# A change to a kernel

A Trainium2 kernel in Tile. Each change is traced through the code before it is run; then its result is given, and at the end why.

## The inputs

From the reference program:

~~~python
D_MODEL = 1024
BATCH = 1
SEQ = 1024
DEPTH = 1
HEAD_DIM = 64
D_ATTN = D_MODEL // 2
D_RWKV = D_MODEL - D_ATTN
D_MIX = D_ATTN + D_RWKV
N_ATTN_HEADS = D_ATTN // HEAD_DIM
N_RWKV_HEADS = D_RWKV // HEAD_DIM
DILATED_BRANCHES = ((128, 1), (512, 4), (2048, 16))
Q_BLOCK = 128
LORA_DECAY = 32
LORA_AAA = 32
LORA_MV = 32
LORA_GATE = 96
D_FF = 4 * D_MODEL
NORM_EPS = 1e-6
GN_EPS = 64e-5
N_SHIFT = 3 * D_RWKV + LORA_DECAY + LORA_AAA + LORA_GATE
N_COLS_FIRST = 3 * D_ATTN + N_SHIFT
N_COLS_REST = N_COLS_FIRST + LORA_MV
kernel_name = "hybrid_dilated_attn_rwkv7_sandwich"
_drawn_inputs = setup_inputs
def setup_inputs(seed: int = 0) -> dict:
    key = jax.random.key(seed)
    ks = iter(jax.random.split(key, 40))
    f32 = jnp.float32
    nrm = lambda shape, scale: jax.random.normal(next(ks), shape, f32) * scale
    gain = lambda shape: 1.0 + nrm(shape, 0.05)
    L1 = DEPTH - 1
    return {
        "x": nrm((BATCH, SEQ, D_MODEL), 1.0),
        "norm_mix_pre": gain((DEPTH, D_MODEL)),
        "norm_mix_post": gain((DEPTH, D_MODEL)),
        "norm_ffn_pre": gain((DEPTH, D_MODEL)),
        "norm_ffn_post": gain((DEPTH, D_MODEL)),
        "w_in_first": nrm((D_MODEL, N_COLS_FIRST), D_MODEL ** -0.5),
        "w_in_rest": nrm((L1, D_MODEL, N_COLS_REST), D_MODEL ** -0.5),
        "mu_shift": jax.random.uniform(next(ks), (DEPTH, N_SHIFT), f32),
        "mu_shift_mv": jax.random.uniform(next(ks), (L1, LORA_MV), f32),
        "attn_out_gain": gain((DEPTH, D_ATTN)),
        "decay_w0": jax.random.uniform(next(ks), (DEPTH, D_RWKV), f32, -5.0, 0.0),
        "decay_up": nrm((DEPTH, LORA_DECAY, D_RWKV), 0.5 * LORA_DECAY ** -0.5),
        "aaa_a0": nrm((DEPTH, D_RWKV), 0.1),
        "aaa_up": nrm((DEPTH, LORA_AAA, D_RWKV), 0.5 * LORA_AAA ** -0.5),
        "mv_v0": nrm((L1, D_RWKV), 0.5),
        "mv_up": nrm((L1, LORA_MV, D_RWKV), 0.5 * LORA_MV ** -0.5),
        "gate_up": nrm((DEPTH, LORA_GATE, D_RWKV), LORA_GATE ** -0.5),
        "k_k": 0.85 + nrm((DEPTH, D_RWKV), 0.1),
        "k_a": 1.0 + nrm((DEPTH, D_RWKV), 0.1),
        "r_k": nrm((DEPTH, N_RWKV_HEADS, HEAD_DIM), 0.1),
        "gn_w": gain((DEPTH, D_RWKV)),
        "gn_b": nrm((DEPTH, D_RWKV), 0.02),
        "w_out": nrm((DEPTH, D_MIX, D_MODEL), D_MIX ** -0.5),
        "w_ffn_up": nrm((DEPTH, D_MODEL, D_FF), D_MODEL ** -0.5),
        "w_ffn_down": nrm((DEPTH, D_FF, D_MODEL), D_FF ** -0.5),
    }
def setup_inputs(seed=0):
    import zlib
    import numpy as np
    out = dict(_drawn_inputs(seed))
    spreads = {}
    factors = {'decay_up': 5.252, 'aaa_a0': 3.836, 'gn_w': 3.302, 'gn_b': 8.0}
    for name, (base, spread) in spreads.items():
        noise = np.random.default_rng([zlib.crc32(name.encode()), seed]).standard_normal(out[name].shape)
        drawn = base * np.exp(spread * noise) if base else spread * noise
        out[name] = __import__('jax').numpy.asarray(drawn.astype(out[name].dtype))
    for name, factor in factors.items():
        out[name] = (out[name] * factor).astype(out[name].dtype)
    return out
~~~

## The kernel

This version passes the check below. Parts that the changes do not touch are left out, as marked.

~~~python
import math
import numpy as np
import concourse.bass as bass
import concourse.tile as tile
from concourse import mybir
F32 = mybir.dt.float32
F32R = mybir.dt.float32r
I32 = mybir.dt.int32
AF = mybir.ActivationFunctionType
OP = mybir.AluOpType
AX = mybir.AxisListType
PSUM = bass.MemoryType.PSUM
DRAM = bass.MemoryType.DRAM
P = 128
S = 1024
D = 1024
KB = D // P
NH = 8
DH = 64
CH = 64
DFF = 4 * D
NORM_EPS = 1e-6
GN_EPS = 64e-5
# ... lines 24 to 30 stand in the diff
PC_W0, PC_A0, PC_KK, PC_KA, PC_RK, PC_N = 34, 38, 42, 46, 50, 54
CC_ID, CC_BONE, CC_MASK, CC_MK32, CC_MN, CC_N = 0, 128, 130, 258, 322, 386
def hybrid_kernel(tc, x, par, cst, strip, win, wup_lora, gup, gnwb, grow, wout, wup, wdown, out, dbg=None):
    nc = tc.nc
    PE, V, A, G = nc.tensor, nc.vector, nc.scalar, nc.gpsimd
    dbg = dbg or {}
    def mm(o, lhsT, rhs, start=True, stop=True):
        return PE.matmul(o, lhsT, rhs, start=start, stop=stop, skip_group_check=True)
    def mm3(o, lh, ll, rh, rl, start, stop):
        mm(o, lh, rh, start, False)
        mm(o, ll, rh, False, False)
        mm(o, lh, rl, False, stop)
    with (
        tc.tile_pool(name="const", bufs=1) as cp,
        tc.tile_pool(name="stage", bufs=2) as stg,
        tc.tile_pool(name="small", bufs=2) as sm,
        tc.tile_pool(name="psum", bufs=2, space=PSUM) as ps,
        tc.tile_pool(name="dram", bufs=1, space=DRAM) as dp,
    ):
        c = cp.tile([P, CC_N], F32, name="cst")
        pr = cp.tile([P, PC_N], F32, name="par")
        ident = c[:, CC_ID:CC_ID + 128]
        bone = c[:, CC_BONE:CC_BONE + 2]
        mask = c[:, CC_MASK:CC_MASK + 128].rearrange("p (a t) -> p a t", a=2)
        def rsqrt(y, xin, n, nm, tg=""):
            p = xin.shape[0]
            ti = sm.tile([P, 16], I32, name=f"rsi_{nm}", tag="rsi" + tg)[:p, :n]
            m = sm.tile([P, 16], F32, name=f"rsm_{nm}", tag="rsm" + tg)[:p, :n]
            V.tensor_scalar(ti, xin.bitcast(I32), 1, None, op0=OP.logical_shift_right)
            V.tensor_scalar(y.bitcast(I32), ti, -1, MAGIC, op0=OP.mult, op1=OP.add)
            for _ in range(3):
                V.tensor_tensor(m, y, y, OP.mult)
                V.scalar_tensor_tensor(m, m, -0.5, xin, OP.mult, OP.mult)
                V.scalar_tensor_tensor(y, m, 1.5, y, OP.add, OP.mult)
        eps = cp.tile([P, 1], F32, name="eps")
        V.memset(eps, NORM_EPS)
        eps1 = cp.tile([P, 1], F32, name="eps1")
        A.activation(eps1, eps, AF.Sqrt)
        def rstd1(y, ssum, nm):
            sq_, v_, m = (sm.tile([P, 1], F32, name=f"r1{c_}_{nm}", tag="r1" + c_, bufs=4) for c_ in "svm")
            A.activation(sq_, ssum, AF.Sqrt, scale=1.0 / D, bias=eps)
            V.tensor_scalar(v_, ssum, -0.5 / D, -0.5 * NORM_EPS, op0=OP.mult, op1=OP.add)
            V.reciprocal(y, sq_)
            V.tensor_tensor(m, y, y, OP.mult)
            V.tensor_tensor(m, m, v_, OP.mult)
            V.scalar_tensor_tensor(y, m, 1.5, y, OP.add, OP.mult)
        r_d = dp.tile([S, 512], F32, name="r_d")
        a_d = dp.tile([S, 512], F32, name="a_d")
        g_d = dp.tile([S, 512], F32, name="g_d")
        x_d = dp.tile([S, D], F32, name="x_d")
        u_d = [dp.tile([P, 16 * 512], F32, name=f"u_d{i}") for i in range(7)]
        t_d = dp.tile([2, 512, S], F32, name="t_d")
# ... lines 83 to 97 left out
        def load_w(src, nm, E=nc.sync):
            raw = stg.tile([P, KB, P], F32, name=f"wr_{nm}", tag="wr", bufs=3)
            E.dma_start(raw, src)
            hi = stg.tile([P, KB, P], F32R, name=f"wh_{nm}", tag="wh")
            lo = stg.tile([P, KB, P], F32R, name=f"wl_{nm}", tag="wl")
            A.activation(hi, raw, AF.Copy)
            return raw, hi, lo
        wslab = lambda i: win[i].rearrange("p (k m) -> p k m", k=KB)
        def proj_mm(nm, hf, hi, lo):
            pz = ps.tile([P, 512], F32, name=f"z_{nm}_{hf}", tag="z")
            ts = slice(hf * 512, hf * 512 + 512)
            for k in range(KB):
                mm3(pz, hi[:, k, :], lo[:, k, :], hT[:, 0, k, ts], hT[:, 1, k, ts], k == 0, k == KB - 1)
            return pz
        def proj(nm, blk, evac):
            raw, hi, lo = load_w(wslab(blk), nm)
            G.tensor_tensor(lo, raw, hi.bitcast(F32), OP.subtract)
            for hf in range(2):
                evac(hf, proj_mm(nm, hf, hi, lo))
# ... lines 117 to 119 left out
        zl = l0.tile([P, S], F32, name="zl")
        z2 = l0.tile([32, S + 1], F32, name="z2")
        with tc.tile_pool(name="xin", bufs=1, side="right") as xp:
# ... lines 123 to 131 left out
            def norm_x(t):
# ... lines 133 to 143 left out
                for q in range(2):
                    tag = ("w", "w") if t % 2 == 0 else ("a", "b")
                    pt = ps.tile([P, 4, P], F32, name=f"xT{t}_{q}", tag=tag[q], bufs=2 if tag[q] == "w" else 1)
                    for b in range(4):
                        kb = 4 * q + b
                        PE.transpose(pt[:, b, :], xt[:, kb * P:(kb + 1) * P], ident)
                    qs = slice(4 * q, 4 * q + 4)
                    A.activation(hT[:, 0, qs, tt], pt, AF.Copy)
                    V.tensor_tensor(hT[:, 1, qs, tt], pt, hT[:, 0, qs, tt].bitcast(F32), OP.subtract)
            def shift_evac(dst, pz, hf, mu, mu_1, carry, o=0):
                A.activation(dst[:, o:o + 512], pz, AF.Copy, scale=mu_1)
# ... lines 155 to 162 left out
            for hf in range(2):
                pg = ps.tile([P, 512], F32, name=f"gp{hf}", tag="z")
                mm(pg, one, gpre[0:1, hf * 512:hf * 512 + 512])
# ... lines 166 to 182 left out
            def low1(hf):
                shift_evac(zl, proj_mm("L1", hf, hi1, lo1), hf, pr[:, PC_MUL:PC_MUL + 1], mu1[:, 12:13], cl, hf * 512)
            def low2(hf):
                pz = ps.tile([P, 512], F32, name=f"z_L2_{hf}", tag="z")
                ts = slice(hf * 512, hf * 512 + 512)
                for k in range(KB):
                    for q in range(2):
                        mm(pz, hi2[:, k, :], hT[:, q, k, ts], k == 0 and q == 0, k == KB - 1 and q == 1)
                zt = xp.tile([32, 512], F32, name=f"zt{hf}", tag="zt")
                A.activation(zt, pz[32:64, :], AF.Copy)
# ... lines 193 to 200 left out
            shift_evac(zl, pz, 0, pr[:, PC_MUL:PC_MUL + 1], mu1[:, 12:13], cl)
# ... lines 202 to 227 left out
            A.activation(th, zl[0:32], AF.Tanh)
            V.tensor_copy(xa0, zl[32:64])
            for dst, src in ((TW, th), (TA, xa0)):
                for r in (0, 64):
                    A.activation(dst[r:r + 32], src, AF.Copy)
# ... lines 233 to 255 left out
        def lora():
# ... lines 257 to 261 left out
            A.activation(sg[0:32], sg[0:32], AF.Tanh, scale=0.5)
            A.activation(sg[64:128], zl[64:128], AF.Tanh, scale=0.5)
            V.tensor_scalar(sg[0:32], sg[0:32], 0.5, 0.5, op0=OP.mult, op1=OP.add)
            V.tensor_scalar(sg[64:128], sg[64:128], 0.5, 0.5, op0=OP.mult, op1=OP.add)
            A.activation(sgh, sg, AF.Copy)
# ... lines 267 to 269 left out
            for b in range(4):
                for q, T_ in ((0, TW), (1, TA)):
                    tl2 = lp.tile([P, S], F32, name=f"tl{b}_{q}", tag="tl2", bufs=2)
                    for hf in range(2):
                        pw = ps.tile([P, 512], F32, name=f"pw_{b}_{q}_{hf}", tag="w")
                        mm(pw, LU[:, q, b * P:(b + 1) * P], T_[:, hf * 512:hf * 512 + 512])
                        A.activation(tl2[:, hf * 512:hf * 512 + 512], pw, AF.Tanh, scale=0.5, bias=w0h[:, 4 * q + b:4 * q + b + 1])
# ... lines 277 to 281 left out
                    out_.append((t_d[q, b * P:(b + 1) * P, :], tl2))
                    if len(out_) > 1:
                        nc.sync.dma_start(*out_.pop(0))
                    yield 0.5, 1.5
            yield 0.0, 3.0
            nc.sync.dma_start(*out_.pop(0))
        def gate():
            for t in range(8):
# ... lines 290 to 293 left out
                A.activation(go, pg, AF.Copy)
                nc.scalar.dma_start(g_d[t * P:(t + 1) * P, :], go)
                yield 0.7, 0.7
# ... lines 297 to 302 left out
        R = {}
        own = (slice(0, 64), slice(64, 128))
        lo, hi = own
# ... lines 306 to 308 left out
        def t5(name, tag, bufs=1):
            return R["p"].tile([P, 512], F32, name=name, tag=tag, bufs=bufs)
        def bank(name, tag, shape=(P, 8, 64), bufs=1):
            return ps.tile(list(shape), F32, name=name, tag=tag, bufs=bufs)
        def norms(p):
            pst = bank(f"pst{p}", "a", (P, 512))
            for f in range(2):
                k_ = KR[4 + p, f]
                sq = t5(f"sq{p}_{f}", "Rt", 2)
                A.activation(sq, k_, AF.Square, scale=pr[:, PC_KK + p:PC_KK + p + 1])
                for t in range(4):
                    mm(pst[:, 8 * f + 2 * t:8 * f + 2 * t + 2], sq[:, t * P:(t + 1) * P], bone)
# ... lines 321 to 324 left out
            yield 2.0, 4.0
        def load_pair(p):
            IN[p] = [R["p"].tile([P, 4, 512], F32, name=f"in{p}_{f}", tag="T1", bufs=2) for f in range(2)]
# ... lines 328 to 330 left out
            yield 0.0, 0.0
        def pre_pair(p):
            col = lambda base: pr[:, base + p:base + p + 1]
            PcL, BON, n2, T = R["PcL"], R["BON"], N2.pop(p), IN.pop(p)
            for f in range(2):
                T[f] = [KR[4 + p, f], T[f][:, 0], T[f][:, 1], KR[p, f]]
            pn = [bank(f"pn{p}_{f}", "bc"[f], (P, 512)) for f in range(2)]
            for f in range(2):
                nb = t5(f"nb{p}_{f}", ("bv", "ysq")[f])
                V.tensor_copy(c8(nb), bc(n2[:, 8 * f:8 * f + 8], 64))
                for t in range(4):
                    PE.transpose(pn[f][:, t * P:(t + 1) * P], nb[:, t * P:(t + 1) * P], ident)
            yield 0.8, 5.0
            N = Ns[p] = R["p"].tile([P, 16, 64], F32, name=f"N{p}", tag="N", bufs=2)
            AB, Pts = [], []
            for f in range(2):
                k_, cum, tha, r_ = T[f]
                Pt = R["p"].tile([P, 8, 65], F32, name=f"P{p}_{f}", tag=("P", "gw0")[f])
                Pts.append(Pt)
                G.memset(Pt[:, :, 0:1], 1.0)
                A.activation(Pt[:, :, 1:65], c8(cum), AF.Exp, scale=-DECAY)
                A.activation(cum, cum, AF.Exp, scale=DECAY)
            for f in range(2):
# ... lines 354 to 357 left out
                ar = R["p"].tile([P, 8, 2, 64], F32, name=f"ar{p}_{f}", tag="HV", bufs=2)
                bk = R["p"].tile([P, 8, 2, 64], F32, name=f"bk{p}_{f}", tag=("AR", "K3")[f])
                AB.append((ar, bk))
# ... lines 361 to 363 left out
                pN = bank(f"pN{p}_{f}", "w", bufs=2)
                for cc in range(8):
                    for h in range(2):
                        mm(pN[own[h], cc], bk[own[h], cc, 0, :], ar[own[h], cc, 0, :])
                V.tensor_tensor(N[:, 8 * f:8 * f + 8], pN, maskn.unsqueeze(1).to_broadcast([P, 8, 64]), OP.mult)
                yield 1.0, (3.0, 2.5)[f]
            for h in range(2):
                nc.sync.dma_start(d_full(n_d[p % 2], h), N[own[h]])
            for f in range(2):
                k_, cum, tha, r_ = T[f]
                ar, bk = AB[f]
                for h in range(2):
                    gcopy(PcL[:, 8 * f:8 * f + 8, p, h], Pts[f][own[h], :, 64])
                G.tensor_tensor(ar[:, :, 1, :], c8(r_), Pts[f][:, :, 1:65], OP.mult)
                km = t5(f"km{p}_{f}", ("bv", "ysq")[f])
                A.activation(km, tha, AF.Identity, scale=ka2[:, p:p + 1], bias=ka2[:, 4 + p:5 + p])
# ... lines 380 to 382 left out
            yield 0.0, 4.0, f"N{p}"
            pb = bank(f"pb{p}", "a", (P, 512))
            for f in range(2):
                for t in range(4):
                    mm(pb[:, 8 * f + 2 * t:8 * f + 2 * t + 2], T[f][3][:, t * P:(t + 1) * P], bone)
            V.tensor_copy(BON[:, :, p, :], pb[:, 0:16].rearrange("p (t h) -> p t h", h=2))
            yield 1.8, 1.0, f"B{p}"
            for f, (ar, bk) in enumerate(AB):
                for d, src in ((ar_d, ar), (bk_d, bk)):
                    for c_ in range(2):
                        nc.sync.dma_start(d[4 * f:4 * f + 4, :, c_, p, :].rearrange("t n m -> n t m"),
                                          src[:, c_::2].rearrange("p t s m -> p t (s m)"))
            yield 0.0, 0.0
        def subst(p):
            nd, zd = n_d[p % 2], z_d[p % 2]
            Gp = R["p"].tile([P, 272], F32, name=f"G{p}", tag="G")
            Zp = R["p"].tile([P, 272], F32, name=f"Zt{p}", tag="Zt")
            Gt, Zt = (t[:, 0:256].rearrange("p (i j) -> p i j", j=16) for t in (Gp, Zp))
            Gb, Zb = (t.rearrange("p (b x) -> p b x", b=2)[:, :, 0:128].rearrange("p b (i j) -> p b i j", j=16) for t in (Gp, Zp))
            nc.sync.dma_start(Gt, d_blk(nd))
            G.memset(Zp, 0.0)
            G.memset(Zp[:, 0:256:17], 1.0)
            V.tensor_copy(Zp[:, 1:255:17], Gp[:, 1:255:17])
            tmp = R["p"].tile([P, 512], F32, name=f"tmp{p}", tag="HX")
# ... lines 407 to 420 left out
            yield 0.0, 16.0
            nc.sync.dma_start(d_blk(zd), Zt)
            yield 0.0, 3.0
        def merge(p):
            N, zd = Ns.pop(p), z_d[p % 2]
            t16 = lambda nm, tag, bufs=1: R["p"].tile([P, 16, 64], F32, name=f"{nm}{p}", tag=tag, bufs=bufs)
            Z, X, W = t16("Z", "Z"), t16("X", "VU"), t16("W", "Zq", 2)
            for h in range(2):
                nc.sync.dma_start(Z[own[h]], d_full(zd, h))
            V.transpose(fl(X), fl(Z))
            yield 0.0, 4.0
            for f in range(2):
                fs = slice(8 * f, 8 * f + 8)
                pu = bank(f"qu1_{p}_{f}", "bc"[f])
                for cc in range(8):
                    for h in (0, 64):
                        mm(pu[h:h + 64, cc], N[h:h + 64, 8 * f + cc], X[h:h + 64, 8 * f + cc])
                A.activation(W[:, fs], pu, AF.Copy)
            yield 2.4, 1.5
            for f in range(2):
                fs = slice(8 * f, 8 * f + 8)
                pu = bank(f"qu2_{p}_{f}", "bc"[f])
                for cc in range(8):
                    for h in (0, 64):
                        mm(pu[h:h + 64, cc], W[h:h + 64, 8 * f + cc], Z[h:h + 64, 8 * f + cc])
                V.copy_predicated(Z[:, fs], mk32.unsqueeze(1).to_broadcast([P, 8, 64]), pu)
            V.transpose(fl(X), fl(Z))
            yield 2.4, 4.0
            pu = bank(f"qu3_{p}", "b", (P, 16, 32))
            for cc in range(16):
                for h in (0, 64):
                    mm(pu[h + 32:h + 64, cc], N[h:h + 32, cc, 32:64], X[h:h + 32, cc, 0:32])
            for h in (0, 64):
                A.activation(W[h + 32:h + 64, :, 0:32], pu[h + 32:h + 64], AF.Copy)
            yield 1.4, 1.8
            pu = bank(f"qu4_{p}", "c", (P, 16, 32))
            for cc in range(16):
                for h in (0, 64):
                    mm(pu[h + 32:h + 64, cc], Z[h + 32:h + 64, cc, 32:64], W[h + 32:h + 64, cc, 0:32])
            for h in (0, 64):
                A.activation(X[h + 32:h + 64, :, 0:32], pu[h + 32:h + 64], AF.Copy)
            yield 1.1, 2.0
            for h in range(2):
                for c_ in range(2):
                    nc.sync.dma_start(zp_d[:, :, c_, p, h, :].rearrange("n r m -> r n m"), X[own[h], c_::2])
            yield 0.0, 0.0
        def unit_ld(n):
            ar = R["p"].tile([P, 2, 4, 2, 64], F32, name=f"AR{n}", tag="AR")
            k3 = R["p"].tile([P, 2, 4, 2, 64], F32, name=f"K3{n}", tag="K3")
            fm = lambda t: t.rearrange("p c q s m -> p (c q s m)")
            nc.sync.dma_start(fm(ar), ar_d[n].rearrange("n c q m -> n (c q m)"))
            nc.sync.dma_start(fm(k3), bk_d[n].rearrange("n c q m -> n (c q m)"))
            IN[n] = (ar, k3)
            yield 0.0, 3.5
        def unit_zl(n):
            ZP[n] = R["p"].tile([64, 16, 64], F32, name=f"Zp{n}", tag="Zq", bufs=2)
            nc.sync.dma_start(fl(ZP[n]), zp_d[n].rearrange("r c q h m -> r (c q h m)"))
            yield 0.0, 3.5
        def unit_ab(n, st):
            sm2 = lambda t: t.rearrange("p s m -> p (s m)")
# ... lines 481 to 486 stand in the diff
                    for h in range(2):
# ... lines 488 to 493 stand in the diff
                        for h in range(2):
# ... lines 495 to 520 stand in the diff
                R["gwb"] = [R["p"].tile([P, 512], F32, name=f"gw{q}", tag=f"gw{q}") for q in range(2)]
                for q in range(2):
                    nc.sync.dma_start(R["gwb"][q], gnwb[q:q + 1, :].to_broadcast([P, 512]))
                HVs[0] = new_HV(0)
                G.memset(HVs[0][lo, 0], 0.0)
            if n < 7:
                HVs[n + 1] = new_HV(n + 1)
            HV = HVs.pop(n)
            VU = R["p"].tile([P, 2, 8, 64], F32, name=f"VU{n}", tag="VU")
            Y = t5(f"Y{n}", "Y", 2)
            ts = slice(n * P, (n + 1) * P)
            for c_ in range(2):
                nc.sync.dma_start(fl(VU[hi, c_]), vc_d[n * P + 64 * c_:n * P + 64 * c_ + 64, :])
# ... lines 534 to 548 stand in the diff
                    V.tensor_tensor(HX, O[lo], HX, OP.add)
                    V.tensor_tensor(dst, HX, bc(R["PcL"][:, 2 * n + c_].rearrange("p q h -> p (q h)"), 64), OP.mult)
                A.activation(c8(Y)[own[c_]], O[hi], AF.Copy)
                if c_ == 0:
                    yield 1.1, 1.5
                    bv, gg = t5(f"bv{n}", "bv"), t5(f"gg{n}", "gg")
                    nc.sync.dma_start(bv, v_d[ts, :])
                    nc.sync.dma_start(gg, g_d[ts, :])
            ysq = t5(f"ysq{n}", "ysq")
            A.activation(ysq, Y, AF.Square)
            vr = sm.tile([P, 8], F32, name=f"vr{n}", tag="vr")
            rs = sm.tile([P, 8], F32, name=f"rs{n}", tag="rs")
            V.tensor_reduce(vr, c8(ysq), axis=AX.X, op=OP.add)
            V.tensor_scalar(vr, vr, 1.0 / DH, GN_EPS, op0=OP.mult, op1=OP.add)
            rsqrt(rs, vr, 8, f"gn{n}", "g")
            V.tensor_tensor(c8(bv), c8(bv), bc(R["BON"][:, n].rearrange("p q h -> p (q h)"), 64), OP.mult)
            G.tensor_tensor(bv, bv, R["gwb"][1], OP.add)
            V.tensor_tensor(c8(Y), c8(Y), bc(rs, 64), OP.mult)
            G.tensor_tensor(Y, Y, R["gwb"][0], OP.mult)
            V.tensor_tensor(Y, Y, bv, OP.add)
            G.tensor_tensor(Y, Y, gg, OP.mult)
            yield 1.1, 10.0, f"C{n}"
            nc.sync.dma_start(r_d[ts, :], Y)
            yield 0.0, 0.0
        def new_HV(n):
            HV = R["p"].tile([P, 2, 8, 64], F32, name=f"HV{n}", tag="HV", bufs=2)
            for c_ in range(2):
                tt = slice(n * P + 64 * c_, n * P + 64 * c_ + 64)
                nc.sync.dma_start(fl(HV[hi, c_]), vc_d[tt, :])
            return HV
        def v_out(p, hf):
            zt_ = VZ.pop((p, hf))
            pv = bank(f"pv{p}_{hf}", "y")
            for t in range(4):
                PE.transpose(fl(pv[:, 2 * t:2 * t + 2]), zt_[:, t * P:(t + 1) * P], ident)
            mv = sm.tile([P, 8], F32, name=f"mv{p}_{hf}", tag="mv")
            V.tensor_reduce(mv, pv, axis=AX.X, op=OP.add)
            V.tensor_scalar(mv, mv, 1.0 / DH, None, op0=OP.mult)
            vt = evp.tile([P, 512], F32, name=f"vt{p}_{hf}", tag="ev", bufs=3)
            vc = evp.tile([P, 512], F32, name=f"vc{p}_{hf}", tag="ev", bufs=3)
            A.activation(c8(vt), pv, AF.Copy)
            V.tensor_tensor(c8(vc), pv, bc(mv, 64), OP.subtract)
            yield 0.5, 3.0
            for d, src in ((v_d, vt), (vc_d, vc)):
                nc.sync.dma_start(d[hf * 512:hf * 512 + 512, p * P:(p + 1) * P].rearrange("(t q) m -> q t m", q=P),
                                  src.rearrange("p (t m) -> p t m", t=4))
            yield 0.0, 2.5
        def proj_spill(nm, i, shift):
            last = [None]
            def ev(hf, pz):
                zt_ = evp.tile([P, 512], F32, name=f"ev_{nm}_{hf}", tag="ev" if i >= 8 else "kr", bufs=3 if i >= 8 else 8)
# ... lines 600 to 602 left out
                    shift_evac(zt_, pz, hf, pr[:, PC_MU + i:PC_MU + i + 1], mu1[:, i:i + 1], last[0])
                elif shift:
                    zb = evp.tile([P, 513], F32, name=f"eb_{nm}_{hf}", tag="eb")
                    if hf == 0:
                        G.memset(zb[:, 0:1], 0.0)
                    else:
                        gcopy(zb[:, 0:1], last[0][:, 512:513])
                    last[0] = zb
                    A.activation(zb[:, 1:513], pz, AF.Copy, scale=pr[:, PC_MU + i:PC_MU + i + 1])
                    A.activation(zt_, pz, AF.Copy, scale=mu1[:, i:i + 1])
                    G.tensor_tensor(zt_, zt_, zb[:, 0:512], OP.add)
                else:
                    A.activation(zt_, pz, AF.Copy)
                if i < 8:
                    KR[i, hf] = zt_
                elif i < 12:
                    VZ[i - 8, hf] = zt_
                else:
                    A.dma_start(zs_d[i, :, hf * 512:hf * 512 + 512], zt_)
            return ev
        def slabs(todo, done):
            def pick():
                j = next((j for j, t in enumerate(todo) if t[3] is None or t[3] in done), None)
                if j is None:
                    return None
                u = todo.pop(j)
                raw, hi_, lo_ = load_w(wslab(2 + u[1]), u[0], A)
                G.tensor_tensor(lo_, raw, hi_.bitcast(F32), OP.subtract)
                return u, hi_, lo_
            nxt = None
            while todo or nxt:
                nxt = nxt or pick()
                if not nxt:
                    yield None
                    continue
                (nm, i, shift, _), hi_, lo_ = nxt
                nxt = pick()
                ev = proj_spill(nm, i, shift)
                for hf in range(2):
                    pz = ps.tile([P, 512], F32, name=f"z_{nm}_{hf}", tag="z")
                    ts = slice(hf * 512, hf * 512 + 512)
                    for k in range(KB):
                        mm3(pz, hi_[:, k, :], lo_[:, k, :], hT[:, 0, k, ts], hT[:, 1, k, ts], k == 0, k == KB - 1)
                        if k == KB - 1:
                            ev(hf, pz)
                        yield 0.7, [f"{nm}_{hf}", nm][:1 + hf] if k == KB - 1 else []
        def drive(todo, jobs):
            now, done, live = 0.0, {}, []
            z = slabs(todo, done)
            jobs = list(jobs)
            while jobs or live:
# ... lines 654 to 663 stand in the diff
                            got = next(e[2], None)
                        if got is None:
                            done[e[1][0]] = now
                            live.remove(e)
                        else:
# ... lines 669 to 681 stand in the diff
                            done[nm] = now
            return z
        def open_units():
            lp_ctx.__exit__(None, None, None)
            l0_ctx.__exit__(None, None, None)
            R["ctx"] = tc.tile_pool(name="rwkv", bufs=1, side="right")
            R["p"] = R["ctx"].__enter__()
            R["PcL"] = R["p"].tile([64, 16, 4, 2], F32, name="PcL")
            R["BON"] = R["p"].tile([P, 8, 4, 2], F32, name="BON")
            yield 0.0, 0.0
        def open_tr():
            R["TR"] = [trp.tile([P, 2, 4, 2, 2, 64], F32, name=f"TR{i}", tag=f"TR{i}") for i in range(2)]
            for i in range(2):
                G.memset(R["TR"][i][hi].rearrange("p c q h s m -> p (c q h) s m")[:, :, 1, :], 0.0)
            yield 0.0, 0.0
        todo = [(f"{n}{p}", 4 * j + p, True, need if p > 1 else None) for p in range(4)
                for j, n, need in ((1, "k", f"N{p - 2}"), (0, "r", f"pre{p - 2}"))]
        todo += [(f"v{p}", 8 + p, True, None) for p in range(4)]
        todo += [(f"{n}{p}", 12 + 4 * j + p, False, "C7" if p == 3 else None) for p in range(4) for j, n in ((0, "aq"), (1, "ak"), (2, "av"))]
        st, HVs, Ns, N2, VZ, KR, IN, ZP = {}, {}, {}, {}, {}, {}, {}, {}
        jobs = [("lora", lora, [], 8.0, 0), ("open", open_units, ["lora"], 0.0, 0)]
        for p in range(4):
            jobs.append((f"norm{p}", lambda p=p: norms(p), ["open", f"k{p}"], 3.0, PRI[0]))
            jobs.append((f"ld{p}", lambda p=p: load_pair(p), [f"B{p - 1}"] if p else ["open"], 0.0, PRI[0]))
            jobs.append((f"pre{p}", lambda p=p: pre_pair(p), [f"norm{p}", f"r{p}", f"ld{p}"] + ([f"pre{p - 1}"] if p else []) + ([f"mrg{p - 2}"] if p > 1 else []), 0.0, PRI[0]))
        for p in range(4):
            jobs.append((f"sub{p}", lambda p=p: subst(p), [f"N{p}"] + ([f"sub{p - 1}"] if p else []) + ([f"mrg{p - 2}"] if p > 1 else []), 0.0, PRI[1]))
            jobs.append((f"mrg{p}", lambda p=p: merge(p), [f"sub{p}"] + ([f"mrg{p - 1}"] if p else []), 0.0, PRI[1]))
        for p in range(4):
            for hf in range(2):
                jobs.append((f"vo{p}_{hf}", lambda p=p, hf=hf: v_out(p, hf), [f"v{p}_{hf}"], 4.0, PRI[0]))
        jobs.append(("gate", gate, ["open"], 4.0, 0))
        jobs.append(("tr", open_tr, ["gate"], 0.0, 0))
        for n in range(8):
# ... lines 716 to 723 stand in the diff
        R["ctx"].__exit__(None, None, None)
        tr_ctx.__exit__(None, None, None)
        ev_ctx.__exit__(None, None, None)
        ev_ctx = tc.tile_pool(name="ev2", bufs=2)
        evp = ev_ctx.__enter__()
        w2_ctx = tc.tile_pool(name="w2", bufs=4, side="right")
        w2p = w2_ctx.__enter__()
        at_ctx = tc.tile_pool(name="attn", bufs=2, side="right")
        ap_ = at_ctx.__enter__()
        sq4 = cp.tile([P, 4, 8], F32, name="sq4")
        sa = cp.tile([P, 2, 8], F32, name="sa")
        stripT = ap_.tile([P, S], F32, name="stripT", bufs=1)
        nc.sync.dma_start(stripT, strip)
        last_av = [None]
        def attn_pair(p):
            QS, KH, KL = [], [], []
            for h in range(2):
                qr = ap_.tile([P, S], F32, name=f"qr{p}_{h}", tag="raw")
                for d in range(2):
                    nc.sync.dma_start(qr[own[d]], zs_d[12 + p, h * 64:h * 64 + 64, :])
                qs = ap_.tile([P, S], F32R, name=f"qs{p}_{h}", tag="qs")
                G.tensor_scalar(qs, qr, -0.125, 0.0, op0=OP.mult, op1=OP.add)
                V.scalar_tensor_tensor(qs[64:128], qr[64:128], -0.125, qs[64:128].bitcast(F32), OP.mult, OP.subtract)
                QS.append(qs)
            for h in range(2):
                kr = ap_.tile([P, S], F32, name=f"kr{p}_{h}", tag="raw")
                for d in range(2):
                    nc.sync.dma_start(kr[own[d]], zs_d[16 + p, h * 64:h * 64 + 64, :])
                kh = ap_.tile([P, S], F32R, name=f"kh{p}_{h}", tag="kh")
                kl = ap_.tile([P, S], F32R, name=f"kl{p}_{h}", tag="kl")
                gcopy(kh, kr)
                V.tensor_tensor(kl, kr, kh.bitcast(F32), OP.subtract)
                KH.append(kh)
                KL.append(kl)
            vT = ap_.tile([P, S], F32, name=f"vT{p}", tag="raw")
            nc.sync.dma_start(vT, zs_d[20 + p])
            Vt = ap_.tile([P, 8, P], F32, name=f"Vt{p}", tag="Vt", bufs=1)
            for q in range(2):
                pt = ps.tile([P, 4, P], F32, name=f"vt{p}_{q}", tag="yb"[q], bufs=1)
                for t in range(4):
                    PE.transpose(pt[:, t], vT[:, (4 * q + t) * P:(4 * q + t + 1) * P], ident)
                A.activation(Vt[:, 4 * q:4 * q + 4, :], pt, AF.Copy)
            den = sm.tile([P, 8, 2], F32, name=f"den{p}", tag="den")
            rden = sm.tile([P, 8, 2], F32, name=f"rden{p}", tag="rden")
            pend = []
            def av(po, i, ii, PTs):
                for h in range(2):
                    for j in range(i + 1):
                        last_av[0] = mm(po[:, ii, h], PTs[h][:, j], Vt[:, j, h * 64:h * 64 + 64], j == 0, j == i)
            for qg in range(2):
                po = ps.tile([P, 4, 2, 64], F32, name=f"po{p}_{qg}", tag="by"[qg], bufs=1)
                for ii in range(4):
# ... lines 776 to 778 left out
                    for h in range(2):
# ... lines 780 to 782 left out
                        for k in range(nbk):
                            lo, hi = 512 * k, min(w, 512 * k + 512)
                            pS = ps.tile([P, 512], F32, name=f"pS{p}_{i}_{h}_{k}", tag="w")
                            for q in range(2):
                                mm(pS[:, :hi - lo], QS[h][:, i * P:(i + 1) * P], (KH, KL)[q][h][:, lo:hi], q == 0, q == 1)
                            so = S - w + lo
                            V.tensor_tensor_reduce(Sx[:, lo:hi], pS[:, :hi - lo], stripT[:, so:so + hi - lo], 1.0,
                                                   3e38 if k == 0 else mn[:, 0:1], OP.add, OP.min,
                                                   accum_out=mn[:, k:k + 1])
                        A.activation(Sx[:, :w], Sx[:, :w], AF.Exp, scale=-1.0, bias=mn[:, nbk - 1:nbk],
                                     accum_out=den[:, i, h:h + 1])
                        PT = ap_.tile([P, 8, P], F32, name=f"PT{p}_{i}_{h}", tag="PT", bufs=4)
                        for k in range(nbk):
                            nb_ = min(4, i + 1 - 4 * k)
                            pt = ps.tile([P, 4, P], F32, name=f"pT{p}_{i}_{h}_{k}", tag="ac"[k], bufs=1)
                            for j in range(nb_):
                                PE.transpose(pt[:, j], Sx[:, (4 * k + j) * P:(4 * k + j + 1) * P], ident)
                            if k == 0:
                                A.activation(PT[:, 0:nb_], pt[:, 0:nb_], AF.Copy)
                            else:
                                V.tensor_copy(PT[:, 4:4 + nb_], pt[:, 0:nb_])
                        PTs.append(PT)
                    pend.append((i, ii, PTs))
# ... lines 806 to 818 left out
        def load_wo(k, pool, tag):
            raw = stg.tile([P, D], F32, name=f"wo{k}", tag="wr", bufs=3)
            nc.sync.dma_start(raw, wout[k * P:(k + 1) * P, :])
            w = WO[k] = pool.tile([P, 2, D], F32R, name=f"WO{k}", tag=tag, bufs=4)
            if k < 4:
                ga = pr[:, PC_GATT + k:PC_GATT + k + 1]
                A.activation(w[:, 0], raw, AF.Copy, scale=ga)
                V.scalar_tensor_tensor(w[:, 1], raw, ga, w[:, 0].bitcast(F32), OP.mult, OP.subtract)
            else:
                A.activation(w[:, 0], raw, AF.Copy)
                G.tensor_tensor(w[:, 1], raw, w[:, 0].bitcast(F32), OP.subtract)
        for p in range(3):
            with tc.high_priority(offset=PRI[3]):
# ... lines 832 to 840 left out
        if "R" in dbg:
            nc.sync.dma_start(dbg["R"], r_d)
# ... lines 843 to 854 left out
        def half_t(t, m, g, tag):
            pt = ps.tile([P, 4, P], F32, name=f"mxt{g}{t}", tag=tag, bufs=2 if tag in "zw" else 1)
            for j in range(4):
                PE.transpose(pt[:, j], m[:, j * P:(j + 1) * P], ident)
            mx = stg.tile([P, 2, 4, P], F32R, name=f"mx{g}{t}", tag="wh" if g == "r" else "wl")
            A.activation(mx[:, 0], pt, AF.Copy)
# ... lines 861 to 866 left out
        def half_a(t, tag):
            m = mp.tile([P, 512], F32, name=f"ma{t}", tag="ma")
            nc.sync.dma_start(m, a_d[t * P:(t + 1) * P, :])
            A.activation(m, m, AF.Copy, scale=sa[:, 1, t:t + 1])
# ... lines 871 to 877 left out
        def mix_x1(t, pm, y=None):
            tt = slice(t * P, (t + 1) * P)
            xt = stg.tile([P, D], F32, name=f"xr{t}", tag="wr", bufs=3)
            nc.sync.dma_start(xt, x[tt, :])
            st = sm.tile([P, 8], F32, name=f"st{t}", tag="st", bufs=4)
# ... lines 883 to 890 left out
            for n in range(2):
                A.activation(jm, src[n], AF.Square, accum_out=st[:, 2 + n:3 + n])
            V.tensor_tensor(st[:, 2:3], st[:, 2:3], st[:, 3:4], OP.add)
            rstd1(st[:, 4:5], st[:, 2:3], f"m{t}")
            for n in range(2):
                ns = slice(n * 512, n * 512 + 512)
                V.scalar_tensor_tensor(y[:, ns], src[n], st[:, 4:5], gpM[:, ns], OP.mult, OP.mult)
# ... lines 898 to 900 left out
            A.activation(jh, y, AF.Square, accum_out=st[:, 5:6])
            rstd1(st[:, 6:7], st[:, 5:6], f"h{t}")
            yg = mp.tile([P, D], F32, name=f"yg{t}", tag="yg")
            V.tensor_tensor(yg, y, gF, OP.mult)
            A.activation(yg, yg, AF.Copy, scale=st[:, 6:7])
            return yg
        def mix_h2(t, yg, between=None):
# ... lines 908 to 911 left out
            for q in range(2):
                pt.append(ps.tile([P, 4, P], F32, name=f"h2t{t}_{q}", tag="cy"[q], bufs=1))
                for j in range(4):
                    PE.transpose(pt[q][:, j], yg[:, (4 * q + j) * P:(4 * q + j + 1) * P], ident)
            for q in range(h, 2):
                A.activation(HB[q, h][:, 0, :, qs], pt[q], AF.Copy)
# ... lines 918 to 922 left out
            V.tensor_tensor(f(T1), pt[0], B11[:, 0, :, qs], OP.subtract)
            V.tensor_tensor(f(T1), f(T1), B11[:, 1, :, qs], OP.subtract)
            V.tensor_tensor(f(T2), pt[1], f(T1), OP.subtract)
# ... lines 926 to 928 left out
            V.tensor_tensor(f(T3), f(T2), B11[:, 0, :, qs], OP.subtract)
            V.tensor_tensor(f(T3), f(T3), B11[:, 1, :, qs], OP.subtract)
            V.tensor_tensor(f(T4), B21[:, 0, :, qs], f(T2), OP.subtract)
# ... lines 932 to 934 left out
        with tc.high_priority(offset=PRI[3]):
            attn_pair(3)
        rx, part, pms = {0: half_r(ORD[0], "z"), 1: half_r(ORD[1], "z")}, {}, {}
        for i in range(2):
# ... lines 939 to 941 left out
            for n in range(2):
                A.activation(part[i][:, n * 512:n * 512 + 512], pr_[n], AF.Copy)
# ... lines 944 to 957 left out
        T2, T1, T3, T4 = (h2p.tile([P, 4, 512], F32, name=f"T{k}", tag="T", bufs=5) for k in (2, 1, 3, 4))
# ... lines 959 to 962 left out
        pe_order = tc.manual_schedule(engines={mybir.EngineType.PE})
        pe_order.__enter__()
        for i in range(8):
# ... lines 966 to 970 left out
            ygs[i] = mix_x1(ORD[i], pms.pop(i), part.get(i))
# ... lines 972 to 979 left out
        XT, YT, ZT = "zzww", "ab", "cy"
        op2 = lambda w, o: tuple((w[q] if isinstance(w, list) else w[:, q])[:, o * 512:o * 512 + 512].rearrange("p (k m) -> p k m", k=4) for q in range(2))
        def bank(nm, tag):
            return ps.tile([P, 512], F32, name=nm, tag=tag, bufs=2 if tag in "zw" else 1)
        def split_w(raw, nm, E=V, pool=None):
            w = (pool or w2p).tile([P, 2, D], F32R, name=f"wo{nm}", tag="w2" if pool is None else "wx", bufs=4 if pool is None else 3)
            n = raw.shape[1]
            A.activation(w[:, 0, 0:n], raw, AF.Copy)
            E.tensor_tensor(w[:, 1, 0:n], raw, w[:, 0, 0:n].bitcast(F32), OP.subtract)
            return w
        def up_raw(cb, nm):
            raw = stg.tile([P, D], F32, name=f"wr_up{nm}", tag="wr", bufs=3)
# ... lines 992 to 994 left out
            s21 = stg.tile([P, D], F32, name=f"s21_{j}", tag="wh")
# ... lines 996 to 1010 left out
        def up_first(j, w):
            XB[j] = bank(f"X{j}", XT[j % 4])
            prod(XB[j], op2(w, 0), HQ[0, 0], True)
            y = bank(f"Y{j}", "w" if j == 2 else YT[j % 2])
# ... lines 1015 to 1022 left out
        TS = {k: [t] for k, t in ((2, T2), (1, T1), (3, T3), (4, T4))}
        early_, late = slice(0, 384), slice(384, 512)
        for k, v in TS.items():
            v.append(tp.tile([P, 4, 512], F32R, name=f"T{k}h", tag="woA", bufs=4))
            A.activation(v[1][:, :, early_], v[0][:, :, early_], AF.Copy)
        def t_low(k, qs, E):
            raw, hi, lo = TS[k]
            E.tensor_tensor(lo[:, :, qs], raw[:, :, qs], hi.bitcast(F32)[:, :, qs], OP.subtract)
        new_low = lambda k: TS[k].append(h2p.tile([P, 4, 512], F32R, name=f"T{k}l", tag="T", bufs=5))
# ... lines 1032 to 1035 left out
        raw = up_raw(4, "e2")
        W1[2] = [stg.tile([P, D], F32R, name=f"w12{q}", tag=("wh", "wl")[q]) for q in range(2)]
        A.activation(W1[2][0], raw, AF.Copy)
        V.tensor_tensor(W1[2][1], raw, W1[2][0].bitcast(F32), OP.subtract)
        def t2_late():
            A.activation(TS[2][1][:, :, late], T2[:, :, late], AF.Copy)
# ... lines 1042 to 1044 left out
        for k in (1, 3, 4):
            A.activation(TS[k][1][:, :, late], TS[k][0][:, :, late], AF.Copy)
# ... lines 1047 to 1052 left out
        with tc.tile_pool(name="ffn", bufs=1) as fp:
# ... lines 1054 to 1062 left out
            def keep(nm, src):
                s = fp.tile([P, 512], F32, name=nm, tag="cp", bufs=3)
                A.activation(s, src, AF.Copy)
# ... lines 1066 to 1071 left out
            def up_last(j, ws, c11):
# ... lines 1073 to 1075 left out
                Z = bank(f"Z{j}", ZT[j % 2])
# ... lines 1077 to 1086 left out
                S = [fp.tile([P, 512], F32, name=f"S{k}_{j}", tag="uq", bufs=8) for k in (1, 2, 3, 4)]
# ... lines 1088 to 1116 left out
        with tc.tile_pool(name="ffd", bufs=1) as fp:
            gpF = fp.tile([P, D], F32, name="gpF")
            E1, E2, E3 = ([fp.tile([P, 512], F32, name=f"E{k}_{q}") for q in range(4)] for k in (1, 2, 3))
            st = fp.tile([P, 8, 4], F32, name="stF")
# ... lines 1121 to 1155 left out
                ur = stg.tile([P, D], F32, name=f"ur{i}_{g}", tag="wr", bufs=3)
# ... lines 1157 to 1168 left out
            def square(src, t, n):
                jk = fp.tile([P, 512], mybir.dt.bfloat16, name=f"jf{t}_{n}", tag="jf", bufs=1)
                A.activation(jk, src, AF.Square, accum_out=st[:, t, n:n + 1])
# ... lines 1172 to 1175 left out
            def final(t, c, xt):
                V.tensor_tensor(st[:, t, 2:3], st[:, t, 0:1], st[:, t, 1:2], OP.add)
                rstd1(st[:, t, 3:4], st[:, t, 2:3], f"f{t}")
                for n in range(2):
                    ns = slice(n * 512, n * 512 + 512)
                    V.scalar_tensor_tensor(xt[:, ns], c[n], st[:, t, 3:4], xt[:, ns], OP.mult, OP.add)
                    nc.sync.dma_start(out[t * P:(t + 1) * P, ns], xt[:, ns])
            gn = (gpF[:, 0:512], gpF[:, 512:1024])
            XB_ = [bank(f"dX{q}", "zzab"[q]) for q in range(4)]
            YB_ = [bank(f"dY{q}", "wwcy"[q]) for q in range(4)]
            for s, (i, bx) in enumerate(((0, "X"), (1, "Y"), (2, "X"), (3, "Z"), (4, "X"), (5, "Z"), (6, "X"))):
                if i == 1:
                    nc.sync.dma_start(gpF, grow[3:4, :].to_broadcast([P, D]))
                if i == 3:
                    YB_ = [bank(f"dZ{q}", "wwcy"[q]) for q in range(4)]
# ... lines 1191 to 1202 left out
                for q in range(4):
                    if i == 0:
                        A.activation(E1[q], pb[q], AF.Copy)
                    elif i == 2:
                        A.activation(E2[q], pb[q], AF.Copy)
                    elif i == 3:
                        A.activation(E3[q], pb[q], AF.Copy)
# ... lines 1210 to 1223 left out
def host_layout(inp):
# ... lines 1225 to 1245 left out
    s_, t_ = np.meshgrid(np.arange(64), np.arange(64), indexing="ij")
    m2 = [np.stack([(s_ < t_) * f, (s_ <= t_) * 1.0], 1) for f in (-0.5, 1.0)]
# ... lines 1248 to 1252 left out
    cst[:, CC_MN:CC_MN + 64] = np.tile((s_ < t_) * -0.5, (2, 1))
# ... lines 1254 to 1270 left out
def kernel(**inputs):
# ... lines 1272 to 1276 left out
    for name in _INS:
        a = np.ascontiguousarray(t[name])
        arrays[f"in_{name}_dram"] = a
        args.append(nc.dram_tensor(f"in_{name}_dram", a.shape, mybir.dt.from_np(a.dtype), kind="ExternalInput").ap())
    args.append(nc.dram_tensor("out_0_dram", (S, D), F32, kind="ExternalOutput").ap())
# ... lines 1282 to 1285 left out
~~~

## The check

Each version is built for the chip and then run in the instruction-level simulator with its race detector on. The run must end, and the outputs must be finite and agree with the reference within bounds. A version can fail by a data race, a semaphore race, a deadlock, NaN or inf, wrong values, a read of memory that it has not written, or a refusal by the build. The simulator fills memory that was never written with NaN and refuses most reads of bytes that still belong to an earlier tile. Tile gives a tile its slot at its first write; tiles of one tag take their slots in the order in which the code first writes them, while other ready work may be reordered; a deadlock over slots is found when the kernel is built.

## Change 1, to the kernel above

~~~diff
--- before.py
+++ after.py
@@ -24,7 +24,7 @@
 MAGIC = 0x5F3759DF
 DECAY = 0.5 * math.exp(-0.5)
 NEG = 1e30
-WAIT = {'mrg1.0': 26.0, 'mrg1.3': 4.0, 'norm3': 3.0, 'mrg2.0': 15.5, 'ab0': 15.5, 'ab1': 5.5, 'mrg3.0': 40.5, 'vo3_1': 8.0, 'c0.3': 2.0, 'c0.1': 3.5, 'c1.2': 5.0, 'e2': 5.0, 'c1.3': 4.0, 'c2.1': 5.0, 'c3.1': 4.5, 'e2.0': 3.0, 'c3': 2.5, 'e4': 1.0, 'c4.1': 1.5, 'c4.2': 3.0, 'e6': 1.0, 'e7': 1.0, 'c5.2': 6.0, 'e6.0': 3.0, 'pre1.0': 10.0, 'vo2_0': 3.5, 'e0': 8.0, 'c1': 2.5, 'mrg0.0': 29.5, 'vo2_1': 5.0, 'c1.1': 3.0, 'vo0_1': 5.0, 'e3': 0.5, 'c2.3': 0.5, 'c3.2': 4.0}
+WAIT = {'mrg1.0': 26.0, 'mrg1.3': 4.0, 'mrg2.0': 15.5, 'mrg3.0': 20.0, 'vo3_1': 8.0, 'pre1.0': 10.0, 'e0': 8.0, 'mrg0.0': 29.5}
 XG = (0, 1, 0, 1, 1, 0, 1, 0)
 PRI = (300, 600, 3500, 2500)
 PC_GPRE, PC_GFFN, PC_GATT, PC_MU, PC_MUL = 0, 8, 16, 20, 32
@@ -481,6 +481,7 @@
             ar, k3 = IN.pop(n)
             T1 = R["p"].tile([P, 2, 4, 2, 2, 64], F32, name=f"T1_{n}", tag="T1", bufs=2)
             T2 = R["TR"][n % 2]
+            st[n] = (T1, T2)
             for c_ in range(2):
                 pp = [bank(f"p{h}_{n}_{c_}", "w", (P, 4, 2, 64), 2) for h in range(2)]
                 for q in range(4):
@@ -488,6 +489,8 @@
                         mm(pp[h][:, q], sm2(k3[own[h], c_, q]), sm2(ar[own[h], c_, q]))
                 for h in range(2):
                     V.tensor_tensor(T1[:, c_, :, h], pp[h], mask.unsqueeze(1).to_broadcast([P, 4, 2, 64]), OP.mult)
+                A.activation(T2[lo, c_].rearrange("p q h s m -> p (q h) s m")[:, :, 1, :],
+                             T1[lo, c_].rearrange("p q h s m -> p (q h) s m")[:, :, 1, :], AF.Copy)
                 if c_ == 0:
                     pt = [bank(f"ptk{h}_{n}", "ab"[h]) for h in range(2)]
                     for cq in range(8):
@@ -495,26 +498,22 @@
                             PE.transpose(pt[h][:, cq], sm2(k3[own[h], cq // 4, cq % 4]), ident[own[h], own[h]])
                     for h in range(2):
                         A.activation(T2[:, :, :, h, 0, :].rearrange("p c q m -> p (c q) m"), pt[h], AF.Copy)
-                    yield 1.7, 2.5
-            flat = lambda t: t.rearrange("p c q h s m -> p (c q h) s m")
-            A.activation(flat(T2[lo])[:, :, 1, :], flat(T1[lo])[:, :, 1, :], AF.Copy)
+                    yield 1.7, 2.5, f"h{n}"
             yield 1.0, 2.5, f"P{n}"
             for h in range(2):
                 nc.sync.dma_start(T1[lo, :, :, h].rearrange("p c q s m -> p (c q) (s m)"),
                                   ar_d[n, own[h]].rearrange("n c q m -> n (c q) m"))
-            st[n] = (T1, T2)
             yield 0.0, 0.0
         def unit_e(n, st):
-            T2 = st[n][1]
+            T2 = R["TR"][n % 2]
             Zp = ZP.pop(n)
             for c_ in range(2):
-                for g in range(2):
-                    E = bank(f"E{n}_{c_}_{g}", "ab"[g], (P, 4, 128))
-                    t2 = T2[lo, c_, 2 * g:2 * g + 2].rearrange("p q h s m -> p (q h) (s m)")
-                    for i in range(4):
-                        mm(E[lo, i], Zp[:, 8 * c_ + 4 * g + i], t2[:, i])
-                    A.activation(t2, E[lo], AF.Copy, scale=-0.5)
-                yield 1.0, 2.0
+                E = bank(f"E{n}_{c_}", "ab"[c_], (P, 4, 128))
+                for i in range(8):
+                    mm(E[own[i % 2], i // 2], Zp[:, 8 * c_ + i], T2[lo, c_, i // 2, i % 2].rearrange("p s m -> p (s m)"))
+                for h in range(2):
+                    A.activation(T2[lo, c_, :, h].rearrange("p q s m -> p q (s m)"), E[own[h]], AF.Copy, scale=-0.5)
+                yield 0.9, 2.0, f"E{n}_{c_}", ((f"P{n}", WAIT.get(f"PE{n}", 3.5)),)
         def unit_c(n, st, HVs):
             T1, T2 = st.pop(n)
             if n == 0:
@@ -534,15 +533,15 @@
             yield 0.0, 0.0
             for c_ in range(2):
                 O = bank(f"O{n}_{c_}", "cy"[c_])
-                for s_ in range(2):
-                    for i in range(8):
+                for i in range(8):
+                    for s_ in range(2):
                         mm(O[own[s_], i], T1[:, c_, i // 2, i % 2, s_, :], HV[:, c_, i], i == 0, False)
                 A.activation(VU[lo, c_], O[lo], AF.Copy)
                 HX = R["p"].tile([64, 8, 64], F32, name=f"HX{n}_{c_}", tag="HX")
                 G.tensor_tensor(HX, HV[lo, c_], VU[lo, c_], OP.subtract)
-                yield 1.1, 1.0
-                for s_ in range(2):
-                    for i in range(8):
+                yield 1.1, 1.0, None, ((f"E{n}_{c_}", WAIT.get(f"EO{n}_{c_}", 1.5)),)
+                for i in range(8):
+                    for s_ in range(2):
                         mm(O[own[s_], i], T2[:, c_, i // 2, i % 2, s_, :], VU[:, c_, i], False, True)
                 if n < 7 or c_ == 0:
                     dst = HV[lo, 1] if c_ == 0 else HVs[n + 1][lo, 0]
@@ -654,10 +653,10 @@
                 for j in list(jobs):
                     if all(x in done for x in j[2]):
                         jobs.remove(j)
-                        live.append([max([done[x] for x in j[2]] + [0.0]) + WAIT.get(j[0], j[3]), j, None, 0])
+                        live.append([max([done[x] for x in j[2]] + [0.0]) + WAIT.get(j[0], j[3]), j, None, 0, ()])
                 live.sort(key=lambda e: order[e[1][0]])
                 for e in live:
-                    if e[0] <= now:
+                    if e[0] <= now and all(x in done and done[x] + d <= now for x, d in e[4]):
                         if e[2] is None:
                             e[2] = e[1][1]()
                         with tc.high_priority(offset=e[1][4]):
@@ -669,13 +668,14 @@
                             now += got[0]
                             e[0] = now + WAIT.get(f"{e[1][0]}.{e[3]}", got[1])
                             e[3] += 1
-                            if len(got) > 2:
+                            if len(got) > 2 and got[2]:
                                 done[got[2]] = now
+                            e[4] = got[3] if len(got) > 3 else ()
                         break
                 else:
                     step = next(z, None)
                     if step is None:
-                        now = min(e[0] for e in live)
+                        now = min(max([e[0]] + [done[x] + d for x, d in e[4]]) for e in live if all(x in done for x, d in e[4]))
                     else:
                         now += step[0]
                         for nm in step[1]:
@@ -716,8 +716,8 @@
             jobs.append((f"ld{n + 4}", lambda n=n: unit_ld(n), [f"P{n - 1}"] if n else ["pre3", "tr"], 0.0 if n else 3.0, PRI[1]))
             jobs.append((f"zl{n}", lambda n=n: unit_zl(n), [f"e{n - 2}"] if n > 1 else ["mrg3"], 0.0 if n > 1 else 3.0, PRI[1]))
             jobs.append((f"ab{n}", lambda n=n: unit_ab(n, st), [f"ld{n + 4}"] + ([f"C{n - 2}"] if n > 1 else []), 0.0, PRI[1]))
-            jobs.append((f"e{n}", lambda n=n: unit_e(n, st), [f"ab{n}", f"zl{n}"] + ([f"e{n - 1}"] if n else []), 0.0, PRI[1]))
-            jobs.append((f"c{n}", lambda n=n: unit_c(n, st, HVs), [f"e{n}"] + [f"vo{p}_{hf}" for p in range(4) for hf in range(2)] + ([f"C{n - 1}"] if n else []), 4.0 if n == 0 else 1.5, PRI[2]))
+            jobs.append((f"e{n}", lambda n=n: unit_e(n, st), [f"h{n}", f"zl{n}"] + ([f"e{n - 1}"] if n else []), 1.0, PRI[1]))
+            jobs.append((f"c{n}", lambda n=n: unit_c(n, st, HVs), [f"ab{n}", "mrg3"] + [f"vo{p}_{hf}" for p in range(4) for hf in range(2)] + ([f"C{n - 1}"] if n else []), 4.0 if n == 0 else 1.5, PRI[2]))
         order = {j[0]: i for i, j in enumerate(jobs)}
         with tc.manual_schedule(engines={mybir.EngineType.PE, mybir.EngineType.SP}):
             rest = drive(todo, jobs)
~~~

### Trace

1. The diff, hunk by hunk.
- `WAIT`: many delays dropped, `mrg3.0` 40.5 to 20.0. Moves emission times only.
- `unit_ab`: `st[n]` is set at the start. The ACT copy of T1[lo] into T2[lo], s=1, is split per `c_`. There is a new event `h{n}`, and the yield formerly after the c_=0 part now carries it.
- `unit_e`: T2 comes from `R["TR"][n % 2]`. There is one bank E per `c_` (tag a, then b), using both partition halves. It adds events `E{n}_{c_}` and gate `P{n}`.
- `unit_c`: matmul loops swapped (i outer, s_ inner). A gate on `E{n}_{c_}` stands before the T2 matmuls.
- `drive`: fifth entry field for gates, and a new `now` jump.
- Jobs: `e{n}` needs `h{n}`; `c{n}` needs `ab{n}` and `mrg3` instead of `e{n}`.

2. T2 writers. T2 is [P,2,4,2,2,64]. In `unit_ab`, c_=0: V writes T1[:,0,:,h] for h=0,1, then ACT copies T1[lo,0], s=1, to T2[lo,0], s=1. Then `A.activation(T2[:, :, :, h, 0, :]...)` fills s=0 for both c. At `h{n}`, T2[lo,0] is complete and T2[lo,1] lacks s=1. On trip c_=1, T2[lo,1], s=1, is copied before `P{n}`. Does anything in `unit_ab` write T2[lo,0] after `h{n}`, over E's result? The c_=1 copy indexes `T2[lo, c_]` with c_=1, which is disjoint. The old whole-range copy is removed, so no.

3. Does the copy read T1[lo] before the DMA overwrites it? The DMA `T1[lo, :, :, h]` comes after `P{n}`, later in program order than both copies. Tile tracks that WAR.

4. `unit_e`, c_=0: it runs after `h{n}` and reads T2[lo,0,...], complete by step 2. It yields `E{n}_0` with gate `(P{n}, 3.5)`. The generator resumes for c_=1 only once `P{n}` is in `done`, so T2[lo,1] is complete when read. After c_=1 the same gate is already met and the generator ends, giving `e{n}`.

5. E indexing. For i=0: Zp[:,8c_], T2[lo,c_,0,0], out E[lo,0]. For i=5: Zp[:,8c_+5], T2[lo,c_,2,1], out E[hi,2]. For i=7: E[hi,3]. Evacuation for h=1 writes T2[lo,c_,:,1] viewed as [64,4,128] from E[hi] [64,4,128]; entry 2 lands in q=2, h=1, the source of i=5. The old order was 4g+i with (q h), the same index. The strides q=256, s=64, m=1 allow (s m) to merge. E is 4*128=512 fp32, one bank.

6. Legality of E[hi]: lhsT and rhs start at partition 0 with K=64, and the output starts at 64. The Trainium skill's TensorE page takes the row tile from the operands' start and the column tile from the output's start, and lets them compose. Could E[lo] and E[hi] writes collide? The PSUM page of the Trainium skill allows different column tiles in one bank on disjoint partitions, and forbids only different row tiles; both have row tile 0. Each matmul uses start=True and clears bits of its own quadrants only, data untouched, and nothing accumulates in E. ACT reads partitions 64-127 and writes 0-63, one input and one output; `A.activation(c8(Y)[own[c_]], O[hi])` for c_=0 has the same form. Tile orders E's same-bank users.

7. In-place T2: the h=0 evacuation writes T2[lo,c_,:,0], read by i=0,2,4,6. All eight matmuls precede both evacuations in the code, so the WAR is recorded and no later matmul needs the old contents.

8. O accumulation after the loop swap. i=0,s_=0 has start and clears quadrants 0,1; i=0,s_=1 clears quadrants 2,3. For i=1..7, start is False with clear bits in fresh columns, so they overwrite. The second round uses start False and accumulates on set bits. Does a later start clear a live group? No start follows i=0, and the second start touches other quadrants. The sums per element have the same terms. K=128 uses one row tile, so the interleaved halves are column tiles.

9. O lives across the gate. O{n}_0 holds bank c and O{n}_1 bank y while `e{n}` proceeds. Who else takes c or y then? `merge` takes b and c, finished through `mrg3`; `v_out` takes y, all eight needed by c; `pre_pair` takes b and c, finished before ld4 and so before ab0. E and ptk use a and b. `unit_ab`'s pp use w and slabs use z. No cycle over banks on the in-order PE stream.

10. T2 read in `unit_c`: after `yield 1.1, 1.0, None, ((f"E{n}_{c_}", ...),)` the T2[:,0] matmuls are emitted only when `E{n}_0` is done, hence after E's activations. c_=1 waits for `E{n}_1`. The middle `yield 1.1, 1.5` resets the gate to (). T2[hi] comes from ptk and the memset. RAW is therefore in program order.

11. Slot reuse with c no longer behind e. `ab{n}` needs `C{n-2}`. `C{n-2}` follows the T2 matmuls of c{n-2}, themselves behind `E{n-2}_1`, so TR[n%2] and the T1 slot (bufs=2) have all users emitted. ab2 reuses TR0 only after C0. Zq (bufs=2): zl2 needs e0, which has read Zp0. AR/K3: ld{n+4} needs P{n-1}, after all k3/ar reads. VU and HX in c0: X3 has VU, and tmp3 has HX in sub3; `mrg3` in c0's list covers both. HV: `ar3_f` ended in pre3. `st.pop(n)` in c would break an e that reads `st`, but e now reads `R["TR"]`.

12. `drive`. The `[..., 0, ()]` entry gives e[4]. The None event is filtered by `and got[2]`. Can the `min(...)` be over nothing? That needs every live entry gated on an absent name. c{n} gated on `E{n}_c` needs e{n}: h{n} is done because ab{n} is, zl{n} follows e{n-2} or mrg3, and e{n-1} is ungated once P{n-1} is done. e{n} gated on `P{n}` has ab{n} live with a two-tuple or event yield and no gate. The chain has no cycle, so some included entry exists. Can `now` stall? An included entry with a bound at or below now would have run in the loop above, with the same `done[x] + d` arithmetic, so now rises.

13. Changed delays and the `ev` tag (bufs=3). Would three held v tiles block vc? vo0_0 fires 4.0 after v0_0. The next evacuation is eight slab steps of 0.7 = 5.6 later, and ready jobs run before any slab step. vo0_1 and vo2_1 fall from 5.0 to 4.0 and vo2_0 rises from 3.5 to 4.0, all under 5.6. At most v2_1, vt, vc are held together; vo2_0's DMAs follow 3.0 later, before vo2_1 wants two slots near 9.6. Closed.

14. Earlier ab0 (15.5 dropped): T1 slots were `in3_f`, last read in pre3, and ld4 requires pre3 and tr. It can now interleave with sub3/mrg3, whose tags in `rwkv` are G, Zt, HX, Z, VU, Zq and banks b, c consumed within a segment; ptk is likewise consumed in its segment. mrg3.0 at 20.0 may make PE wait longer for X, whose producer is emitted earlier. Pool contents do not grow.

15. Weighing: no fault was found. The riskiest new access is c_=0 of `unit_e` reading T2[lo,0] before `ab{n}` ends; it is closed by the per-`c_` ACT copy placed before `yield 1.7, 2.5, f"h{n}"`, with c_=1 closed by gate `P{n}`. Left-out lines in slabs and pools leave a small risk of a slot cycle from the new timing. The forecast is a pass.

Verdict before the run: it passes the check (chance of passing: 87 in 100).

### Result

The version passed the check.

## Why change 1 passed

A near version deadlocked:

~~~text
DeadlockException: Deadlock detected!
Tile VU0_2970 (needed by I-2972, InstDMACopy from kernel.py::532) is waiting for a slot of tag 'VU' of pool 'rwkv' (bufs=1); all of that tag's slots are held by X3_2873.
Tile wh_ak1_3209 (needed by I-3211, InstActivation from kernel.py::103) is waiting for a slot of tag 'wh' of pool 'stage' (bufs=2); all of that tag's slots are held by wh_aq1_3039, wh_av0_2860.
Tile wr_ak2_4339 (needed by I-4340, InstDMACopy from kernel.py::100) is waiting for a slot of tag 'wr' of pool 'stage' (bufs=3); all of that tag's slots are held by wr_ak1_3207, wr_aq2_3439, wr_av1_3312.
[cut]
~~~

From that version to this one (the hunks that bear on the fault; 4 others are left out):

~~~diff
--- before.py
+++ after.py
@@ -718,5 +718,5 @@
             jobs.append((f"ab{n}", lambda n=n: unit_ab(n, st), [f"ld{n + 4}"] + ([f"C{n - 2}"] if n > 1 else []), 0.0, PRI[1]))
             jobs.append((f"e{n}", lambda n=n: unit_e(n, st), [f"h{n}", f"zl{n}"] + ([f"e{n - 1}"] if n else []), 1.0, PRI[1]))
-            jobs.append((f"c{n}", lambda n=n: unit_c(n, st, HVs), [f"ab{n}"] + [f"vo{p}_{hf}" for p in range(4) for hf in range(2)] + ([f"C{n - 1}"] if n else []), 4.0 if n == 0 else 1.5, PRI[2]))
+            jobs.append((f"c{n}", lambda n=n: unit_c(n, st, HVs), [f"ab{n}", "mrg3"] + [f"vo{p}_{hf}" for p in range(4) for hf in range(2)] + ([f"C{n - 1}"] if n else []), 4.0 if n == 0 else 1.5, PRI[2]))
         order = {j[0]: i for i, j in enumerate(jobs)}
         with tc.manual_schedule(engines={mybir.EngineType.PE, mybir.EngineType.SP}):
~~~

The easiest place to break was tag `VU` in pool `rwkv` (bufs=1). `merge(3)` holds it as X3, and `unit_c(0)` takes it as VU0 in its first segment, by the load `nc.sync.dma_start(fl(VU[hi, c_]), vc_d...)`. SP and PE are under `manual_schedule`, so their instructions keep emission order. Before the change, `c0` waited for `e0`, hence for `zl0` and `mrg3`. The change starts `c{n}` from `ab{n}`, which removes that chain. `[f"ab{n}", "mrg3"]` restores the order.

The near version had only `[f"ab{n}"]` there. Its build reports that VU0, needed by I-2972, waits while X3_2873 holds the only slot. Likely the VU0 load stood on SP ahead of the `zp_d` stores that read X3, so X3 could not be released. The message does not name that pair. The `wh` and `wr` waits are likely consequences. The gates' new delays move emission times only; `mrg3` guarantees the order at any timing. Whether the delays alone would have built is not run.

The rule comes from the message and the stated slot behaviour: with one buffer, the old tile's last user must be able to run before the new tile's first write. The new T2 reads are kept right by the per-`c_` copy before `h{n}` and by the gates on `P{n}` and `E{n}_{c_}`.

On a chip. No chip run of this version is shown, and a pass in the simulator leaves that open.

The trace in hindsight. The forecast was right. Step 11 decided it: "VU and HX in c0: X3 has VU" and "`mrg3` in c0's list covers both", which is the very pair of tiles in the near version's message. Step 15 ranked the T2 read as riskiest, while the near version broke at VU. One figure in step 13 is off. `done` for `v0_0` is set after the 0.7 of the step that evacuates it, and the next evacuation is emitted at the start of the eighth step after that, so the limit is seven steps or 4.9, not 5.6. The changed delays of 4.0 still fit. The result settles step 15's doubt about a slot cycle from the new timing, and steps 13 and 14 on the `ev` slots and the earlier `ab0`. Step 13 estimated emission times from the printed slab steps without the full slot history.

To carry over. When a change starts a job from an earlier event in a manually ordered schedule, list the single-buffer tags the job writes first and check that its remaining prerequisites still cover the last user of each earlier tile.
